# Expert loop: token-index, gather and scatter-index work moved one block further ahead

A Trainium2 kernel in raw Bass, reviewed for correctness before it was run.

## The reference

~~~python
import jax
import jax.numpy as jnp
from jax import lax
import numpy as np
D_MODEL = 1024
BATCH = 1
SEQ = 512
DEPTH = 1
GRID_W = 64
CTX_LEN = 256
RET_HEADS = 4
RET_W = D_MODEL // 2
RET_HEAD_DIM = RET_W // RET_HEADS
MLSTM_HEADS = 4
MLSTM_W = D_MODEL // 2
MLSTM_HEAD_DIM = MLSTM_W // MLSTM_HEADS
MIX_W = RET_W + MLSTM_W
GATE_COLS = 4 * MLSTM_HEADS
IN_COLS = 4 * RET_W + 4 * MLSTM_W + GATE_COLS
CONV_W = 3
CHUNK = 128
ROPE_BASE = 10000.0
N_EXPERTS = 64
TOP_K = 8
N_GROUPS = 8
TOPK_GROUPS = 4
EXPERT_FF = 256
SHARED_FF = 256
ROUTED_SCALE = 2.5
EXPERT_BLOCK = 128
N_MOD = 6
EPS = 1e-6
kernel_name = 'hybrid_retention_mlstm_moe_dit_block'
def rmsnorm(x, g):
    x32 = x.astype(jnp.float32)
    y = x32 * lax.rsqrt(jnp.mean(x32 * x32, axis=-1, keepdims=True) + EPS)
    return (y * g.astype(jnp.float32)).astype(x.dtype)
def modulate(h, shift, scale):
    return h * (1.0 + scale) + shift
def head_norm(t, gain):
    t32 = t.astype(jnp.float32)
    mu = jnp.mean(t32, axis=-1, keepdims=True)
    var = jnp.mean(jnp.square(t32 - mu), axis=-1, keepdims=True)
    y = (t32 - mu) * lax.rsqrt(var + EPS)
    B, H, N, Dh = t.shape
    return y.transpose(0, 2, 1, 3).reshape(B, N, H * Dh) * gain.astype(jnp.float32)
def split_heads(t, n_heads):
    B, N, W = t.shape
    return t.reshape(B, N, n_heads, W // n_heads).transpose(0, 2, 1, 3)
def flip_seq(t):
    return None if t is None else jnp.flip(t, axis=2)
def to_chunks(t):
    B, H, N = t.shape[:3]
    return jnp.moveaxis(t.reshape(B, H, N // CHUNK, CHUNK, *t.shape[3:]), 2, 0)
def from_chunks(t):
    t = jnp.moveaxis(t, 0, 2)
    B, H, nc, C = t.shape[:4]
    return t.reshape(B, H, nc * C, *t.shape[4:])
def rope_tables(rows, cols):
    quarter = RET_HEAD_DIM // 4
    freqs = ROPE_BASE ** (-jnp.arange(quarter, dtype=jnp.float32) / quarter)
    ang = jnp.concatenate([rows[:, None] * freqs, cols[:, None] * freqs], axis=-1)
    return jnp.cos(ang), jnp.sin(ang)
def rope_2d(t, cos, sin):
    half = t.shape[-1] // 2
    t1, t2 = t[..., :half], t[..., half:]
    cos = cos.astype(t.dtype)[None, None]
    sin = sin.astype(t.dtype)[None, None]
    return jnp.concatenate([t1 * cos - t2 * sin, t2 * cos + t1 * sin], axis=-1)
def conv3(t, w, b):
    tp = jnp.pad(t, ((0, 0), (1, 1), (0, 0)))
    return tp[:, :-2] * w[0] + tp[:, 1:-1] * w[1] + tp[:, 2:] * w[2] + b
def retention_scan(q, k, v, log_gamma, s0):
    idx = jnp.arange(CHUNK, dtype=jnp.float32)
    lg = log_gamma[:, None]
    k_decay = jnp.exp((CHUNK - 1 - idx) * lg)[None, :, :, None]
    q_decay = jnp.exp((idx + 1) * lg)[None, :, :, None]
    chunk_decay = jnp.exp(CHUNK * log_gamma)[None, :, None, None]
    rel = idx[:, None] - idx[None, :]
    intra = jnp.where(rel >= 0, jnp.exp(jnp.maximum(rel, 0.0) * lg[:, :, None]), 0.0)[None]
    xs = (to_chunks(k), to_chunks(v)) + (() if q is None else (to_chunks(q),))
    def step(S, blk):
        kb, vb = blk[0], blk[1]
        S_next = S * chunk_decay + jnp.einsum('bhcd,bhce->bhde', kb * k_decay, vb)
        if q is None:
            return S_next, None
        qb = blk[2]
        scores = jnp.einsum('bhid,bhjd->bhij', qb, kb) * intra
        out = (jnp.einsum('bhij,bhje->bhie', scores, vb)
               + jnp.einsum('bhid,bhde->bhie', qb * q_decay, S))
        return S_next, out
    s_fin, outs = lax.scan(step, s0, xs)
    return (None if q is None else from_chunks(outs)), s_fin
def mlstm_scan(q, k, v, i_pre, f_pre, state0):
    idx = jnp.arange(CHUNK)
    causal = (idx[:, None] >= idx[None, :])
    log_f = jax.nn.log_sigmoid(f_pre)
    xs = (to_chunks(k), to_chunks(v), to_chunks(i_pre), to_chunks(log_f)) + (
        () if q is None else (to_chunks(q),))
    def step(carry, blk):
        Cm, n, m = carry
        kb, vb, ib, lfb = blk[0], blk[1], blk[2], blk[3]
        b = jnp.cumsum(lfb, axis=-1)
        b_tot = b[..., -1]
        log_ws = b_tot[..., None] - b + ib
        m_next = jnp.maximum(b_tot + m, jnp.max(log_ws, axis=-1))
        decay_prev = jnp.exp(b_tot + m - m_next)
        ws = jnp.exp(log_ws - m_next[..., None])
        C_next = decay_prev[..., None, None] * Cm + jnp.einsum('bhcd,bhce->bhde', kb * ws[..., None], vb)
        n_next = decay_prev[..., None] * n + jnp.einsum('bhc,bhcd->bhd', ws, kb)
        if q is None:
            return (C_next, n_next, m_next), None
        qb = blk[4]
        log_w = jnp.where(causal, b[..., :, None] - b[..., None, :] + ib[..., None, :], -jnp.inf)
        log_inter = b + m[..., None]
        m_i = jnp.maximum(log_inter, jnp.max(log_w, axis=-1))
        w = jnp.exp(log_w - m_i[..., None])
        inter = jnp.exp(log_inter - m_i)
        scores = jnp.einsum('bhid,bhjd->bhij', qb, kb) * w
        num = (jnp.einsum('bhij,bhje->bhie', scores, vb)
               + inter[..., None] * jnp.einsum('bhid,bhde->bhie', qb, Cm))
        den = jnp.sum(scores, axis=-1) + inter * jnp.einsum('bhid,bhd->bhi', qb, n)
        h = num / jnp.maximum(jnp.abs(den), jnp.exp(-m_i))[..., None]
        return (C_next, n_next, m_next), h
    s_fin, outs = lax.scan(step, state0, xs)
    return (None if q is None else from_chunks(outs)), s_fin
def zero_states(B):
    r = jnp.zeros((B, RET_HEADS, RET_HEAD_DIM, RET_HEAD_DIM), jnp.float32)
    m = (jnp.zeros((B, MLSTM_HEADS, MLSTM_HEAD_DIM, MLSTM_HEAD_DIM), jnp.float32),
         jnp.zeros((B, MLSTM_HEADS, MLSTM_HEAD_DIM), jnp.float32),
         jnp.zeros((B, MLSTM_HEADS), jnp.float32))
    return (r, r, m, m)
def mixer_sublayer(h, rope, init, w_in, log_decay, ret_norm_g, conv_w, conv_b,
                   gate_b, mlstm_norm_g, w_out, with_output):
    B, N, _ = h.shape
    R, M = RET_W, MLSTM_W
    p = h @ w_in
    rq, rk, rv, rg = p[..., :R], p[..., R:2 * R], p[..., 2 * R:3 * R], p[..., 3 * R:4 * R]
    o0 = 4 * R
    mqk = jax.nn.silu(conv3(p[..., o0:o0 + 2 * M], conv_w, conv_b))
    mv = p[..., o0 + 2 * M:o0 + 3 * M]
    mo = p[..., o0 + 3 * M:o0 + 4 * M]
    gates = (p[..., o0 + 4 * M:].astype(jnp.float32) + gate_b.astype(jnp.float32).reshape(-1))
    gates = gates.reshape(B, N, 4, MLSTM_HEADS).transpose(2, 0, 3, 1)
    i_f, f_f, i_b, f_b = gates[0], gates[1], gates[2], gates[3]
    rq = split_heads(rq, RET_HEADS) * (RET_HEAD_DIM ** -0.5)
    rk = split_heads(rk, RET_HEADS)
    if rope is not None:
        rq = rope_2d(rq, *rope)
        rk = rope_2d(rk, *rope)
    rv = split_heads(rv, RET_HEADS)
    mq = split_heads(mqk[..., :M], MLSTM_HEADS)
    mk = split_heads(mqk[..., M:], MLSTM_HEADS) * (MLSTM_HEAD_DIM ** -0.5)
    mv = split_heads(mv, MLSTM_HEADS)
    log_gamma = -jnp.exp(log_decay.astype(jnp.float32))
    qr = rq if with_output else None
    qm = mq if with_output else None
    rs_f, rs_b, ms_f, ms_b = init
    ret_f, rs_f = retention_scan(qr, rk, rv, log_gamma[0], rs_f)
    ret_b, rs_b = retention_scan(flip_seq(qr), flip_seq(rk), flip_seq(rv), log_gamma[1], rs_b)
    ml_f, ms_f = mlstm_scan(qm, mk, mv, i_f, f_f, ms_f)
    ml_b, ms_b = mlstm_scan(flip_seq(qm), flip_seq(mk), flip_seq(mv), flip_seq(i_b), flip_seq(f_b), ms_b)
    states = (rs_f, rs_b, ms_f, ms_b)
    if not with_output:
        return None, states
    ret = head_norm(ret_f + flip_seq(ret_b), ret_norm_g) * jax.nn.silu(rg.astype(jnp.float32))
    mls = head_norm(ml_f + flip_seq(ml_b), mlstm_norm_g) * jax.nn.sigmoid(mo.astype(jnp.float32))
    y = jnp.concatenate([ret, mls], axis=-1).astype(h.dtype) @ w_out
    return y, states
def swiglu(t, wg, wu, wd):
    return (jax.nn.silu(t @ wg) * (t @ wu)) @ wd
def routed_experts(t, eidx, wts, w_gate, w_up, w_down):
    T, D = t.shape
    A = T * TOP_K
    e_flat = eidx.reshape(-1)
    tok_flat = jnp.repeat(jnp.arange(T, dtype=jnp.int32), TOP_K)
    w_flat = wts.reshape(-1)
    order = jnp.argsort(e_flat)
    e_s, tok_s, w_s = e_flat[order], tok_flat[order], w_flat[order]
    sizes = jnp.zeros((N_EXPERTS,), jnp.int32).at[e_flat].add(1)
    starts = jnp.cumsum(sizes) - sizes
    padded = (sizes + EXPERT_BLOCK - 1) // EXPERT_BLOCK * EXPERT_BLOCK
    pends = jnp.cumsum(padded)
    pstarts = pends - padded
    dest = pstarts[e_s] + (jnp.arange(A, dtype=jnp.int32) - starts[e_s])
    P = -(-(A + N_EXPERTS * (EXPERT_BLOCK - 1)) // EXPERT_BLOCK) * EXPERT_BLOCK
    NB = P // EXPERT_BLOCK
    buf_tok = jnp.zeros((P,), jnp.int32).at[dest].set(tok_s)
    buf_w = jnp.zeros((P,), t.dtype).at[dest].set(w_s)
    block_e = jnp.clip(jnp.searchsorted(pends, jnp.arange(NB, dtype=jnp.int32) * EXPERT_BLOCK,
                                        side='right'), 0, N_EXPERTS - 1)
    def body(y, blk):
        tok, wb, e = blk
        xb = t[tok]
        hb = jax.nn.silu(xb @ w_gate[e]) * (xb @ w_up[e])
        return y.at[tok].add((hb @ w_down[e]) * wb[:, None]), None
    y, _ = lax.scan(body, jnp.zeros_like(t),
                    (buf_tok.reshape(NB, EXPERT_BLOCK), buf_w.reshape(NB, EXPERT_BLOCK), block_e))
    return y
def moe_ffn(h, w_router, router_bias, w_gate, w_up, w_down, ws_gate, ws_up, ws_down):
    B, N, D = h.shape
    T = B * N
    t = h.reshape(T, D)
    scores = jax.nn.sigmoid((t @ w_router).astype(jnp.float32))
    sel = scores + router_bias.astype(jnp.float32)
    grp = lax.top_k(sel.reshape(T, N_GROUPS, N_EXPERTS // N_GROUPS), 2)[0].sum(-1)
    _, gidx = lax.top_k(grp, TOPK_GROUPS)
    gmask = jax.nn.one_hot(gidx, N_GROUPS, dtype=jnp.float32).sum(1) > 0
    emask = jnp.repeat(gmask, N_EXPERTS // N_GROUPS, axis=1)
    _, eidx = lax.top_k(jnp.where(emask, sel, -jnp.inf), TOP_K)
    wts = jnp.take_along_axis(scores, eidx, axis=1)
    wts = wts / jnp.sum(wts, axis=-1, keepdims=True) * ROUTED_SCALE
    routed = routed_experts(t, eidx, wts.astype(t.dtype), w_gate, w_up, w_down)
    shared = swiglu(t, ws_gate, ws_up, ws_down)
    return (routed + shared).reshape(B, N, D)
def setup_inputs(seed: int = 0) -> dict:
    key = jax.random.key(seed)
    ks = jax.random.split(key, 24)
    f32 = jnp.float32
    def nrm(k, shape, scale):
        return jax.random.normal(k, shape, f32) * scale
    D = D_MODEL
    decay_base = jnp.asarray(np.log(-np.log(1.0 - 2.0 ** (-5.0 - np.arange(RET_HEADS)))), dtype=f32)
    fb = jnp.linspace(3.0, 6.0, MLSTM_HEADS, dtype=f32)
    zb = jnp.zeros((MLSTM_HEADS,), f32)
    gate_base = jnp.stack([zb, fb, zb, fb])
    return {
        'x': nrm(ks[0], (BATCH, SEQ, D), 1.0),
        'c': nrm(ks[1], (BATCH, D), 1.0),
        'ctx': nrm(ks[2], (BATCH, CTX_LEN, D), 1.0),
        'c_ctx': nrm(ks[3], (D,), 1.0),
        'w_mod': nrm(ks[4], (DEPTH, D, N_MOD * D), D ** -0.5),
        'b_mod': nrm(ks[5], (DEPTH, N_MOD * D), 0.02),
        'norm_g': 1.0 + nrm(ks[6], (DEPTH, 4, D), 0.05),
        'w_in': nrm(ks[7], (DEPTH, D, IN_COLS), D ** -0.5),
        'ret_log_decay': decay_base[None, None, :] + nrm(ks[8], (DEPTH, 2, RET_HEADS), 0.1),
        'ret_norm_g': 1.0 + nrm(ks[9], (DEPTH, RET_W), 0.05),
        'mlstm_conv_w': nrm(ks[10], (DEPTH, CONV_W, 2 * MLSTM_W), CONV_W ** -0.5),
        'mlstm_conv_b': nrm(ks[11], (DEPTH, 2 * MLSTM_W), 0.02),
        'mlstm_gate_b': gate_base[None] + nrm(ks[12], (DEPTH, 4, MLSTM_HEADS), 0.1),
        'mlstm_norm_g': 1.0 + nrm(ks[13], (DEPTH, MLSTM_W), 0.05),
        'w_out': nrm(ks[14], (DEPTH, MIX_W, D), MIX_W ** -0.5),
        'w_router': nrm(ks[15], (DEPTH, D, N_EXPERTS), D ** -0.5),
        'router_bias': nrm(ks[16], (DEPTH, N_EXPERTS), 0.01),
        'w_gate': nrm(ks[17], (DEPTH, N_EXPERTS, D, EXPERT_FF), D ** -0.5),
        'w_up': nrm(ks[18], (DEPTH, N_EXPERTS, D, EXPERT_FF), D ** -0.5),
        'w_down': nrm(ks[19], (DEPTH, N_EXPERTS, EXPERT_FF, D), EXPERT_FF ** -0.5),
        'ws_gate': nrm(ks[20], (DEPTH, D, SHARED_FF), D ** -0.5),
        'ws_up': nrm(ks[21], (DEPTH, D, SHARED_FF), D ** -0.5),
        'ws_down': nrm(ks[22], (DEPTH, SHARED_FF, D), SHARED_FF ** -0.5),
    }
def reference(x, c, ctx, c_ctx, w_mod, b_mod, norm_g, w_in, ret_log_decay, ret_norm_g,
              mlstm_conv_w, mlstm_conv_b, mlstm_gate_b, mlstm_norm_g, w_out, w_router,
              router_bias, w_gate, w_up, w_down, ws_gate, ws_up, ws_down):
    B, N, D = x.shape
    ROWS = N // GRID_W
    rows = jnp.repeat(jnp.arange(ROWS, dtype=jnp.float32), GRID_W)
    cols = jnp.tile(jnp.arange(GRID_W, dtype=jnp.float32), ROWS)
    rope = rope_tables(rows, cols)
    for l in range(DEPTH):
        last = l == DEPTH - 1
        mod = (jax.nn.silu(c) @ w_mod[l] + b_mod[l]).reshape(B, N_MOD, D)
        sh1, sc1, g1, sh2, sc2, g2 = [mod[:, i][:, None, :] for i in range(N_MOD)]
        mod_c = (jax.nn.silu(c_ctx) @ w_mod[l] + b_mod[l]).reshape(N_MOD, D)
        csh1, csc1, cg1, csh2, csc2, cg2 = [mod_c[i] for i in range(N_MOD)]
        mix_params = (w_in[l], ret_log_decay[l], ret_norm_g[l], mlstm_conv_w[l], mlstm_conv_b[l],
                      mlstm_gate_b[l], mlstm_norm_g[l], w_out[l])
        h_ctx = modulate(rmsnorm(ctx, norm_g[l, 0]), csh1, csc1)
        y_ctx, ctx_states = mixer_sublayer(h_ctx, None, zero_states(ctx.shape[0]), *mix_params,
                                           with_output=not last)
        h_lat = modulate(rmsnorm(x, norm_g[l, 0]), sh1, sc1)
        y_lat, _ = mixer_sublayer(h_lat, rope, ctx_states, *mix_params, with_output=True)
        x = x + g1 * rmsnorm(y_lat, norm_g[l, 1])
        moe_params = (w_router[l], router_bias[l], w_gate[l], w_up[l], w_down[l],
                      ws_gate[l], ws_up[l], ws_down[l])
        if not last:
            ctx = ctx + cg1 * rmsnorm(y_ctx, norm_g[l, 1])
            hc = modulate(rmsnorm(ctx, norm_g[l, 2]), csh2, csc2)
            ctx = ctx + cg2 * rmsnorm(moe_ffn(hc, *moe_params), norm_g[l, 3])
        h = modulate(rmsnorm(x, norm_g[l, 2]), sh2, sc2)
        x = x + g2 * rmsnorm(moe_ffn(h, *moe_params), norm_g[l, 3])
    return x
_drawn_inputs = setup_inputs
def setup_inputs(seed=0):
    import zlib
    import numpy as np
    out = dict(_drawn_inputs(seed))
    spreads = {}
    factors = {'mlstm_conv_b': 6.794}
    for name, (base, spread) in spreads.items():
        noise = np.random.default_rng([zlib.crc32(name.encode()), seed]).standard_normal(out[name].shape)
        drawn = base * np.exp(spread * noise) if base else spread * noise
        out[name] = jnp.asarray(drawn.astype(out[name].dtype))
    for name, factor in factors.items():
        out[name] = (out[name] * factor).astype(out[name].dtype)
    return out
~~~

## The kernel before

This version passed the check below.

Parts that the change does not touch are left out, as marked.

~~~python
from contextlib import ExitStack
import numpy as np
import concourse.bass as bass
from concourse import mybir
F32 = mybir.dt.float32
I32 = mybir.dt.int32
U32 = mybir.dt.uint32
ALU = mybir.AluOpType
ACT = mybir.ActivationFunctionType
AX = mybir.AxisListType
P = 128
D = 1024
KD = D // P
SEQ, CTX = 512, 256
TL, TC = SEQ // P, CTX // P
H = 4
HD = 128
W = H * HD
CHUNKS = TL + TC
GRID_W = 64
NE, TOPK, NG = 64, 8, 8
FF = 256
ROUTED_SCALE = 2.5
EPS = 1e-6
SCALE = HD ** -0.5
BIG = 1e30
U = 3
MAX_BLOCKS = NE + SEQ * TOPK // P - 1
ITERS = -(-MAX_BLOCKS // U)
LIST = U * ITERS + 3
CODES = NE + 1
LEVELS = SEQ // P
SMALL = P // 2
TRASH = SEQ
CONST = {}
_at = 0
for _name, _n in [("ident", P), ("iota", P), ("iota64", P), ("ones", P), ("le", P), ("lt", P), ("relp", P), ("reln", P),
                  ("negf", P), ("negb", P), ("ge", P), ("p", 1), ("rp", 1), ("p1", 1), ("rp1", 1),
                  ("trash", 1), ("half", 1), ("slot", 1), ("tok1", TL), ("eps", 1), ("sel", H * P), ("cos", TL * 64), ("sin", TL * 64)]:
    CONST[_name] = (_at, _at + _n)
    _at += _n
NCONST = _at
def constants():
    c = np.zeros((P, NCONST), np.float32)
    p = np.arange(P, dtype=np.float32)[:, None]
    m = np.arange(P, dtype=np.float32)[None, :]
    def put(name, v):
        a, b = CONST[name]
        c[:, a:b] = v
    put("ident", np.eye(P))
    put("iota", np.broadcast_to(m, (P, P)))
    put("iota64", np.broadcast_to(m % 64, (P, P)))
    put("ones", 1.0)
    put("le", p <= m)
    put("lt", p < m)
    put("ge", p >= m)
    put("relp", np.maximum(m - p, 0))
    put("reln", np.maximum(p - m, 0))
    put("negf", np.where(m >= p, 0.0, BIG))
    put("negb", np.where(m <= p, 0.0, BIG))
    put("p", p)
    put("rp", P - 1 - p)
# ... lines 63 to 104 left out
IN_SLABS = {4: 5 * W, 5: 6 * W, 6: W, 7: 2 * W, 8: 4 * W, 9: 0, 10: 3 * W, 11: 7 * W}
SLABS = 20
NSLOT = 3
NBANK = 6
def build(nc, t, out, upto=5):
    ctx = ExitStack()
    with ctx:
        def sb(name, shape, dt=F32):
            return ctx.enter_context(nc.sbuf_tensor(name, shape, dt))
        def sem(name):
            return ctx.enter_context(nc.semaphore(name))
        h_dram = nc.dram_tensor("h_rows", (SEQ, D), F32, kind="Internal").ap()
        y_dram = nc.dram_tensor("y_rows", (SEQ + P, D), F32, kind="Internal").ap()
        m_dram = nc.dram_tensor("mod_rows", (4, D), F32, kind="Internal").ap()
        CT = sb("CT", [P, NCONST])
        X = sb("X", [P, TL, D])
        RING = sb("RING", [P, U * 6144])
        PR = sb("PR", [P, 24600])
        ST = sb("ST", [P, 2056])
        DM = sb("DM", [P, H, P])
        VECT = sb("VECT", [P, 72])
        CC = sb("CC", [P, 2, KD])
        MM = sb("MM", [P, 2, 16])
        MODA = sb("MODA", [P, 2, KD])
        SS = sb("SS", [P, 6])
        RST = sb("RST", [P, 6])
        WG = sb("WG", [P, KD, 16])
        GT = sb("GT", [P, CHUNKS, 16])
        COL = sb("COL", [P, 12, 16])
        LG = sb("LG", [P, 8])
        RARG = sb("RARG", [P, 3, 8])
        RDEC = sb("RDEC", [P, 3, 8])
        DPB = sb("DPB", [P, H, 12])
        GB = sb("GB", [4, 4])
        MST = sb("MST", [4, 2, 8])
        DEN = sb("DEN", [P, 8])
        IDX = sb("IDX", [P, U, 3], U32)
        WCOL = sb("WCOL", [P, U, 1])
        TOK = sb("TOK", [P, U, 1])
        RHS = sb("RHS", [P, U, TL, 3])
        PS = ctx.enter_context(nc.psum_tensor("PS", [P, 8, 512], F32))
# ... lines 146 to 158 left out
        BLI = CT[0:1, CONST["sel"][0]:CONST["sel"][0] + 4 * LIST + NE + 2].bitcast(I32)
        slab = [ring(s * 4096, 4096).rearrange("p (k n) -> p k n", k=KD) for s in range(NSLOT)]
        HT = ring(12288, 4096).rearrange("p (k n) -> p k n", k=KD)
        HTC = ring(16384, 2048).rearrange("p (k n) -> p k n", k=KD)
        RK = heads(pr(0, 2048))
        RV = heads(pr(2048, 2048))
        MQT = pr(4096, 2048).rearrange("p (h n) -> p h n", h=H)
        MKT = pr(6144, 2048).rearrange("p (h n) -> p h n", h=H)
        MK = heads(pr(8192, 2048))
        RQT = pr(10240, 2048).rearrange("p (h n) -> p h n", h=H)
        RKT = pr(12288, 2048).rearrange("p (h n) -> p h n", h=H)
        MV = heads(pr(14336, 2064), 129)
        RKC = heads(pr(16400, 1024))
        RVC = heads(pr(17424, 1024))
        MVC = heads(pr(18448, 1032), 129)
        MKC = heads(pr(19480, 1024))
        RG = pr(20504, 2048).rearrange("p (t n) -> p t n", t=TL)
        MO = pr(22552, 2048).rearrange("p (t n) -> p t n", t=TL)
        MKTC = pr(10240, 1024).rearrange("p (h n) -> p h n", h=H)
        XN = pr(12288, 6144).rearrange("p (t n) -> p t n", t=6)
        XC = pr(4096, 2048).rearrange("p (t n) -> p t n", t=TC)
        VEC = ring(0, P, 72)
        MODROW = ST[0:2, 0:2048]
        ACC = ST[:, 0:1024].rearrange("p (b n) -> p b n", b=2)
        RQS = ST[:, 1024:2048].rearrange("p (b n) -> p b n", b=2)
# ... lines 184 to 210 left out
        with nc.Block() as block:
# ... lines 212 to 233 left out
            @block.gpsimd
            def _(pool):
                pool.wait_ge(ps_full, at["xcT", KD - 1] + 1)
                nc.gpsimd.memset(MV[:, :, :, HD:HD + 1], 1.0)
                nc.gpsimd.memset(MVC[:, :, :, HD:HD + 1], 1.0)
# ... lines 239 to 317 left out
            def _(dve):
# ... lines 319 to 345 left out
                for n, (what, _, i) in enumerate(jobs):
# ... lines 347 to 361 left out
                    elif what in ("mk", "mkc", "mq"):
                        dve.wait_ge(ps_full, n + 1)
                        N = CTX if what == "mkc" else SEQ
# ... lines 365 to 394 left out
            def _(pe):
                pe.wait_ge(ld_const, 16)
                pe.wait_ge(ld_vec, 16 * 6)
                for n, (what, s, i) in enumerate(jobs):
# ... lines 399 to 422 left out
                    elif what in ("mk", "mkc", "mq"):
                        evacuated(pe, at["xcT", KD - 1])
                        h = HTC if what == "mkc" else HT
                        N = CTX if what == "mkc" else SEQ
# ... lines 427 to 449 left out
        UNITS = 2 * CHUNKS
        STEPS = CHUNKS
# ... lines 452 to 459 left out
        KINDS = {
# ... lines 461 to 472 left out
        GR = rows4(0, 3072).rearrange("p (k n) -> p k n", k=4)
        BB = rows4(3072, 1536).rearrange("p (d n) -> p d n", d=2)
        AR = rows4(4608, 1536).rearrange("p (d n) -> p d n", d=2)
        AA = rows4(6144, 1536).rearrange("p (d n) -> p d n", d=2)
        TT = ring(7680, 1536)
        LF = rows4(9216, 1536).rearrange("p (d n) -> p d n", d=2)
        ZF = rows4(10752, 1536).rearrange("p (d n) -> p d n", d=2)
# ... lines 480 to 482 left out
        DPE = sb("DPE", [4, 12])
        OR = ring(12288, 2048).rearrange("p (t h n) -> p t h n", t=TL, h=H)
        OM = ring(14336, 2048).rearrange("p (t h n) -> p t h n", t=TL, h=H)
        PT = ring(16384, 512).rearrange("p (h n) -> p h n", h=H)
        KDB = ring(16896, 512).rearrange("p (h n) -> p h n", h=H)
        ZE = ring(17408, 512).rearrange("p (h n) -> p h n", h=H)
        PT2 = ring(17920, 512).rearrange("p (h n) -> p h n", h=H)
        KWB = ring(9216, 512).rearrange("p (h n) -> p h n", h=H)
        TI = ring(9728, 516).rearrange("p (a n) -> p a n", a=2)
        ND = ring(10752, 516)
        SR = ST[:, 0:1024].rearrange("p (d h n) -> p d h n", d=2, h=H)
        SM = ST[:, 1024:2056].rearrange("p (d h n) -> p d h n", d=2, h=H)
# ... lines 495 to 504 left out
        with nc.Block() as block:
# ... lines 506 to 509 left out
            @block.gpsimd
            def _(pool):
                nc.gpsimd.memset(TT, 0.0).then_inc(tt_zero, 1)
            @block.scalar
# ... lines 514 to 751 left out
        WO = ring(0, 8192).rearrange("p (k n) -> p k n", k=KD)
        WR = ring(8192, 512).rearrange("p (k n) -> p k n", k=KD)
        RB = ring(8704, NE)
        SHG = pr(0, 2048).rearrange("p (k n) -> p k n", k=KD)
        SHU = pr(2048, 2048).rearrange("p (k n) -> p k n", k=KD)
        SHD = pr(4096, 2048).rearrange("p (c n) -> p c n", c=2)
        HT2 = pr(6144, 4096).rearrange("p (k n) -> p k n", k=KD)
        BC = pr(10240, 4096).rearrange("p (m n) -> p m n", m=4)
        YN = pr(14336, 1024)
        YT = pr(15360, 1024).rearrange("p (k n) -> p k n", k=KD)
        TB = pr(16384, 1024)
        HP = pr(17408, 2048).rearrange("p (b n) -> p b n", b=2)
        GAIN = pr(19456, 1024)
        FOLD = [ring(8768, 1024), ring(9792, 1024), ring(10816, 1024), ring(16384, 1024), ring(17408, 1024), ST[:, 0:1024], ST[:, 1024:2048]]
        SHS = ST[:, 0:512].rearrange("p (b n) -> p b n", b=2)
        SHH = ST[:, 512:1024].rearrange("p (b n) -> p b n", b=2)
        SHT = ST[:, 1024:1536].rearrange("p (b c n) -> p b c n", b=2, c=2)
        SHY = pr(14336, 2048).rearrange("p (b n) -> p b n", b=2)
        ZERO = pr(16384, 1024)
        RWL = pr(22520, 2080).rearrange("p (t l c w) -> p t l c w", t=TL, l=LEVELS, w=2)
        RWLc = pr(22520, 2080).rearrange("p (t c w) -> p t c w", t=TL, w=2)
        BNS = ring(11840, 48).rearrange("p (j n) -> p j n", n=6)
        MVR = ring(11888, 16).rearrange("p (j n) -> p j n", n=2)
# ... lines 775 to 777 left out
        SC = rt(0, 256).rearrange("p (t e) -> p t e", t=TL)
        SEL = rt(256, 64)
        SELM = rt(320, 64)
        REP = rt(384, 64)
        MSK = rt(448, 256).rearrange("p (t e) -> p t e", t=TL)
        WGT = rt(704, 256).rearrange("p (t e) -> p t e", t=TL)
        M8 = rt(960, 64)
        GRP = rt(1024, 12)
        G8 = rt(1036, 12)
        GRR = rt(1048, 12)
        GMK = rt(1060, 8)
        GNEG = rt(1068, 8)
        T8 = rt(1076, 8)
        WS = rt(1084, 2)
        CNT = rt(1090, 4)
        PEND = rt(1096, 1)
        CMP = rt(1100, LIST)
        CMP2 = rt(1200, LIST)
        NTOK = rt(1300, 1)
        JST = rt(1302, 4 * LIST + 2 + NE)
        BLF = pr(19456, 6 * LIST, 1).rearrange("p (a n) -> p a n", a=6)
# ... lines 799 to 803 left out
        y_st2 = sem("c_yst2")
        sc_done = sem("sc_done")
        msk_ok, rank_full, cnt_full, cmp_in, cmp_ok, list_full, pend_full, bl_ok = (sem("c_" + n) for n in (
            "msk", "rankf", "cntf", "cmpin", "cmp", "listf", "pendf", "bl"))
# ... lines 808 to 834 left out
        with nc.Block() as block:
# ... lines 836 to 857 left out
            @block.gpsimd
            def _(pool):
                pool.wait_ge(ld_gain, 32)
                for i in range(TL):
                    nc.gpsimd.tensor_tensor(RG[:, i], RG[:, i], GAIN[:, 0:W], ALU.mult)
                    nc.gpsimd.tensor_tensor(MO[:, i], MO[:, i], GAIN[:, W:2 * W], ALU.mult).then_inc(gated, 1)
                pool.wait_ge(zero_ok, 1)
                for lo in (0, SMALL):
                    pool.dma_start(y_dram[TRASH + lo:TRASH + lo + SMALL, :], ZERO[lo:lo + SMALL]).then_inc(sc_done, 16)
                pool.wait_ge(sc_done, 32)
            @block.scalar
            def _(act):
# ... lines 870 to 908 left out
            def _(dve):
# ... lines 910 to 994 left out
                o(nc.vector.tensor_copy(PEND[0:NE], PS[0:NE, 7, 1:2]))
                o(nc.vector.tensor_scalar(CMP[0:NE, :], const("iota", NE)[:, 0:LIST], PEND[0:NE], None, ALU.is_ge))
                o(nc.vector.tensor_tensor(PEND[0:NE], PEND[0:NE], CNT[0:NE, 0:1], ALU.subtract))
                nc.vector.scalar_tensor_tensor(out=CMP2[0:NE, :], in0=const("iota", NE)[:, 0:LIST], scalar=PEND[0:NE], in1=CMP[0:NE, :],
                                               op0=ALU.is_ge, op1=ALU.subtract).then_inc(cmp_ok, 1)
                dve.wait_ge(list_full, 1)
                o(nc.vector.tensor_copy(JST[0:1, :], PS[0:1, 7, 2:4 + 4 * LIST + NE]))
                e_j, st_j, n_j, slot_j = (JST[0:1, m * LIST:(m + 1) * LIST] for m in range(4))
                total = JST[0:1, 4 * LIST:4 * LIST + 1]
                code, expert, small, slot, level, full = (BLF[:, m, :] for m in range(6))
                o(nc.vector.tensor_tensor(level, const("iota", 1)[:, 0:LIST], st_j, ALU.subtract))
                o(nc.vector.tensor_scalar(level, level, float(LEVELS - 1), None, ALU.min))
                nc.vector.scalar_tensor_tensor(out=code, in0=level, scalar=float(CODES), in1=e_j, op0=ALU.mult, op1=ALU.add)
# ... lines 1008 to 1010 left out
                o(nc.vector.tensor_scalar(small, full, float(SMALL), None, ALU.is_le))
                o(nc.vector.tensor_copy(BLI[:, 0:4 * LIST], BLF[:, 0:4, :].rearrange("p a n -> p (a n)")))
                nc.vector.tensor_scalar(BLI[:, 4 * LIST:4 * LIST + NE + 1], JST[0:1, 4 * LIST + 1:], 1.0, None, ALU.add)
                o(nc.vector.tensor_scalar(full[:, 0:ITERS], const("iota", 1)[:, 0:ITERS], float(U), total, ALU.mult, ALU.is_lt))
                o(nc.vector.reduce_sum(full[:, ITERS:ITERS + 1], full[:, 0:ITERS], AX.X))
                nc.vector.tensor_copy(BLI[:, 4 * LIST + NE + 1:], full[:, ITERS:ITERS + 1]).then_inc(bl_ok, 1)
                dve.wait_ge(bl_ok, 1)
                nc.vector.memset(pr(0, 1024 * U), 0.0)
# ... lines 1019 to 1021 left out
            def _(pe):
# ... lines 1023 to 1104 left out
                pe.wait_ge(cmp_ok, 1)
                nc.tensor.matmul(PS[0:1, 7, 2:2 + LIST], const("ones", NE)[:, 0:1], CMP[0:NE, :], start=True, stop=True)
                nc.tensor.matmul(PS[0:1, 7, 2 + LIST:2 + 2 * LIST], CNT[0:NE, 0:1], CMP[0:NE, :], start=True, stop=True)
                nc.tensor.matmul(PS[0:1, 7, 2 + 2 * LIST:2 + 3 * LIST], NTOK[0:NE, 0:1], CMP2[0:NE, :], start=True, stop=True)
                nc.tensor.matmul(PS[0:1, 7, 2 + 3 * LIST:2 + 4 * LIST], const("slot", NE), CMP2[0:NE, :], start=True, stop=True)
                nc.tensor.matmul(PS[0:1, 7, 2 + 4 * LIST:3 + 4 * LIST], CNT[0:NE, 0:1], const("ones", NE)[:, 0:1], start=True, stop=True)
                nc.tensor.matmul(PS[0:1, 7, 3 + 4 * LIST:4 + 4 * LIST + NE], CNT[0:NE, 0:1], const("lt", NE)[:, 0:NE + 1], start=True, stop=True).then_inc(list_full, 1)
        if upto == 3:
            return
        XB = pr(0, 1024 * U).rearrange("p (u n) -> p u n", u=U)
        XBT = pr(3072, 1024 * U).rearrange("p (u k n) -> p u k n", u=U, k=KD)
        YB = pr(6144, 1024 * U).rearrange("p (u n) -> p u n", u=U)
        OH = pr(9216, 512).rearrange("p (t n) -> p t n", t=TL)
        SG = pr(14336, FF * U).rearrange("p (u n) -> p u n", u=U)
        HB = pr(15104, FF * U).rearrange("p (u n) -> p u n", u=U)
        HBT = pr(15872, FF * U).rearrange("p (u n) -> p u n", u=U)
        EQ = pr(16640, U)
        EQ2 = pr(16644, U)
        WSLOT = RING.rearrange("p (s n) -> p s n", n=2048)
# ... lines 1124 to 1126 left out
        y_half = y_dram.rearrange("r (s n) -> (r s) n", s=2)
        CODE, EXPERT, SMALLS, SLOT, BEFORE1 = (m * LIST for m in range(5))
        def entry(eng, what, j, hi):
            return eng.value_load(BLI[0:1, bass.ds(j + what, 1)], min_val=0, max_val=hi)
        w_ld = [[sem(f"{name}_ld{u}") for u in range(U)] for name, *_ in weights]
        x_ld = [sem(f"x_ld{u}") for u in range(U)]
        gu_full = sem("e_guf")
        gu_arrived, down_arrived = sem("gu_arrived"), sem("down_arrived")
        act_round, dve_round, pe_round = (sem(n + "_round") for n in ("act", "dve", "pe"))
        rhs_ok, oh_ok, idx_full, eq_ok, idx_ok, xT_full, xT_out = (sem("e_" + n) for n in (
            "rhs", "oh", "idxf", "eq", "idx", "xTf", "xTo"))
        silu2_ok, hid2_ok, h2T_full, h2T_out, y_full, y_act, y_dve = (sem("e_" + n) for n in (
# ... lines 1139 to 1141 left out
        def rounds(eng):
            return eng.snap(eng.value_load(BLI[0:1, 4 * LIST + NE + 1:4 * LIST + NE + 2], min_val=1, max_val=ITERS))
        with nc.Block() as block:
            @block.sync
# ... lines 1146 to 1170 left out
                    down_complete((u - 2) % U, count if u != 1 else count + (-16))
                for u in range(U):
                    for m in range(3 if u < U - 1 else 2):
                        load(m, u, u)
                for u in range(U - 1):
                    gu_complete(u, 16)
                down_complete(0, 16)
                with sp.Fori(1, NE // U) as i:
                    for u in range(U):
                        step(i * U + u, u, i * 16 + (16 if u else 0))
                step(NE - 1, 0, 16 * ((NE - 2) // U + 1))
                sp.wait_ge(y_full, blocks_before(NE - U))
                load(2, NE - 1, 0)
                gu_complete(0, 16 * ((NE - 1) // U + 1))
                down_complete(2, 16 * ((NE - 2) // U + 1))
                down_complete(0, 16 * ((NE - 1) // U + 1))
            @block.gpsimd
            def _(pool):
                def gather(j, u, v):
                    small = pool.snap(entry(pool, SMALLS, j, 1))
                    pool.wait_ge(idx_ok, v)
                    pool.sem_inc(gather_go, 1)
                    with pool.If(small > 0):
                        nc.gpsimd.indirect_dma_start(
                            out=XB[0:SMALL, u], out_offset=None, in_=h_dram,
                            in_offset=bass.IndirectOffsetOnAxis(ap=IDX[0:SMALL, u, 0:1], axis=0)).then_inc(x_ld[u], 16)
                    with pool.Else():
                        nc.gpsimd.indirect_dma_start(
                            out=XB[:, u], out_offset=None, in_=h_dram,
                            in_offset=bass.IndirectOffsetOnAxis(ap=IDX[:, u, 0:1], axis=0)).then_inc(x_ld[u], 16)
                for u in range(U):
                    gather(u, u, u + 1)
                n_rounds = rounds(pool)
                with pool.Fori(0, ITERS) as i:
                    with pool.If(i < n_rounds):
                        for u in range(U):
                            pool.wait_ge(xT_full, i * U + (u + 1))
                            gather(i * U + (u + 3), u, i * U + (u + 4))
                            small = pool.snap(entry(pool, SMALLS, i * U + u, 1))
                            pool.wait_ge(y_act, i * U + (u + 2))
                            pool.wait_ge(y_dve, i * U + (u + 1))
                            pool.wait_ge(sidx_ok, i * U + (u + 1))
                            pool.wait_ge(sc_done, i * (16 * U) + 16 * (u + 2))
                            pool.sem_inc(scatter_go, 1)
                            with pool.If(small > 0):
                                nc.gpsimd.indirect_dma_start(
                                    out=y_half, out_offset=bass.IndirectOffsetOnAxis(ap=IDX[:, u, 2:3], axis=0),
                                    in_=YB[:, u, 0:512], in_offset=None, compute_op=ALU.add).then_inc(sc_done, 16)
                            with pool.Else():
                                nc.gpsimd.indirect_dma_start(
                                    out=y_dram, out_offset=bass.IndirectOffsetOnAxis(ap=IDX[:, u, 1:2], axis=0),
                                    in_=YB[:, u], in_offset=None, compute_op=ALU.add).then_inc(sc_done, 16)
                        pool.sem_inc(scatter_go, 1)
                pool.wait_ge(sc_done, n_rounds * (16 * U) + 32)
                pool.wait_ge(x_ld[U - 1], n_rounds * 16 + 16)
            @block.scalar
            def _(act):
                def silu(j, u, v):
                    small = act.snap(entry(act, SMALLS, j, 1))
                    act.wait_ge(gu_full, v + 1)
                    with act.If(small > 0):
                        nc.scalar.activation(SG[:, u, 0:P], PS[:, 0, 0:P], ACT.Silu).then_inc(silu2_ok, 1)
                    with act.Else():
                        nc.scalar.activation(SG[:, u], PS[:, 0, 0:FF], ACT.Silu).then_inc(silu2_ok, 1)
                def xT_evacuate(u, v):
                    act.wait_ge(xT_full, v)
                    for half in range(2):
                        ins = nc.scalar.copy(XBT[:, u, half * 4:half * 4 + 4, :], PS[:, 2 + half, :].rearrange("p (k n) -> p k n", k=4))
                    ins.then_inc(xT_out, 1)
                act.sem_inc(y_act, 1)
                xT_evacuate(0, 1)
                silu(0, 0, 1)
                xT_evacuate(1, 2)
                n_rounds = rounds(act)
                with act.Fori(0, ITERS) as i:
                    with act.If(i < n_rounds):
                        for u in range(U):
                            silu(i * U + (u + 1), (u + 1) % U, i * U + (u + 2))
                            xT_evacuate((u + 2) % U, i * U + (u + 3))
                            small = act.snap(entry(act, SMALLS, i * U + u, 1))
                            act.wait_ge(sc_done, i * (16 * U) + 16 * (u + 1))
                            act.wait_ge(y_full, i * U + (u + 2))
                            with act.If(small > 0):
                                nc.scalar.copy(YB[:, u, 0:512], PS[:, 6, :]).then_inc(y_act, 1)
                            with act.Else():
                                nc.scalar.copy(YB[:, u, 0:512], PS[:, 6, :]).then_inc(y_act, 1)
                        act.sem_inc(act_round, 1)
            @block.vector
            def _(dve):
                def one_hot(j, u, v):
                    code = entry(dve, CODE, j, CODES * LEVELS - 1)
                    nc.vector.tensor_copy(RHS[:, u, :, 0:2], RWLc[:, :, bass.ds(code, 1), :].rearrange("p t c w -> p t (c w)")).then_inc(rhs_ok, 1)
                    small = entry(dve, SMALLS, j, 1)
                    slots = CT[:, bass.ds(small * P + CONST["iota"][0], P)]
                    dve.wait_ge(rhs_ok, v)
                    for c in range(TL):
                        ins = nc.vector.tensor_scalar(OH[:, c], slots, RHS[:, u, c, 0:1], None, ALU.is_equal)
                    ins.then_inc(oh_ok, 1)
                def indices(u, v):
                    dve.wait_ge(idx_full, v)
                    nc.vector.tensor_scalar(IDX[:, u, 0:1], PS[:, 5, 1:2], 1.0, 0.0, ALU.subtract, ALU.max)
                    nc.vector.tensor_copy(WCOL[:, u], PS[:, 5, 0:1])
                    nc.vector.tensor_copy(TOK[:, u], PS[:, 5, 1:2]).then_inc(idx_ok, 1)
                def scatter_index(u, v):
                    dve.wait_ge(idx_ok, v)
                    nc.vector.tensor_scalar(EQ[:, u:u + 1], TOK[:, u], 0.0, const("trash"), ALU.is_equal, ALU.mult).then_inc(eq_ok, 1)
                    dve.wait_ge(eq_ok, v + v + (-1))
                    nc.vector.tensor_scalar(EQ2[:, u:u + 1], EQ[:, u:u + 1], 2.0, const("half"), ALU.mult, ALU.add).then_inc(eq_ok, 1)
                    nc.vector.tensor_scalar(IDX[:, u, 1:2], TOK[:, u], 1.0, EQ[:, u:u + 1], ALU.subtract, ALU.add)
                    dve.wait_ge(eq_ok, v + v)
                    nc.vector.tensor_scalar(IDX[:, u, 2:3], TOK[:, u], 2.0, EQ2[:, u:u + 1], ALU.mult, ALU.add).then_inc(sidx_ok, 1)
                def hidden(j, u, v):
                    small = dve.snap(entry(dve, SMALLS, j, 1))
                    with dve.If(small > 0):
                        dve.wait_ge(silu2_ok, v)
                        nc.vector.scalar_tensor_tensor(out=HB[:, u, 0:P], in0=SG[:, u, 0:P], scalar=WCOL[:, u], in1=PS[:, 0, P:2 * P],
                                                       op0=ALU.mult, op1=ALU.mult).then_inc(hid2_ok, 1)
                    with dve.Else():
                        dve.wait_ge(silu2_ok, v)
                        nc.vector.scalar_tensor_tensor(out=HB[:, u], in0=SG[:, u], scalar=WCOL[:, u], in1=PS[:, 0, FF:2 * FF],
                                                       op0=ALU.mult, op1=ALU.mult).then_inc(hid2_ok, 1)
                for u in range(U):
                    one_hot(u, u, u + 1)
                    indices(u, u + 1)
                hidden(0, 0, 1)
                n_rounds = rounds(dve)
                with dve.Fori(0, ITERS) as i:
                    with dve.If(i < n_rounds):
                        for u in range(U):
                            small = dve.snap(entry(dve, SMALLS, i * U + u, 1))
                            dve.wait_ge(sc_done, i * (16 * U) + 16 * (u + 1))
                            scatter_index(u, i * U + (u + 1))
                            one_hot(i * U + (u + 3), u, i * U + (u + 4))
                            with dve.If(small > 0):
                                dve.wait_ge(h2T_full, i * U + (u + 1))
                                nc.vector.tensor_copy(HBT[:, u, 0:P], PS[:, 4, 0:P]).then_inc(h2T_out, 1)
                            with dve.Else():
                                dve.wait_ge(h2T_full, i * U + (u + 1))
                                nc.vector.tensor_copy(HBT[:, u], PS[:, 4, 0:FF]).then_inc(h2T_out, 1)
                            hidden(i * U + (u + 1), (u + 1) % U, i * U + (u + 2))
                            indices(u, i * U + (u + 4))
                            with dve.If(small > 0):
                                dve.sem_inc(y_dve, 1)
                            with dve.Else():
                                dve.wait_ge(y_full, i * U + (u + 2))
                                nc.vector.tensor_copy(YB[:, u, 512:1024], PS[:, 7, :]).then_inc(y_dve, 1)
                        dve.sem_inc(dve_round, 1)
            @block.tensor
            def _(pe):
                def slots(u, v, first=False):
                    if not first:
                        pe.wait_ge(idx_ok, v + (-1))
                    pe.wait_ge(oh_ok, v)
                    for c in range(TL):
                        last = nc.tensor.matmul(PS[:, 5, 0:2], OH[:, c], RHS[:, u, c, 1:3], start=c == 0, stop=c == TL - 1)
                    last.then_inc(idx_full, 1)
                def transpose_x(u, arrived):
                    pe.wait_ge(x_ld[u], arrived)
                    for k in range(KD):
                        last = nc.tensor.transpose(PS[:, 2 + k // 4, (k % 4) * P:(k % 4 + 1) * P], XB[:, u, k * P:(k + 1) * P], ident)
                    last.then_inc(xT_full, 1)
                def gate_up_small(u, s):
                    for k in range(KD):
                        for c in range(2):
                            last = nc.tensor.matmul(PS[c * SMALL:(c + 1) * SMALL, 0, 0:FF], XBT[:, u, k, 0:SMALL],
                                                    WSLOT[:, 3 * s:3 * s + 2, k * FF + c * P:k * FF + (c + 1) * P], start=k == 0, stop=k == KD - 1)
                    last.then_inc(gu_full, 1)
                def down_small(u, s):
                    for c in range(2):
                        for half in range(2):
                            last = nc.tensor.matmul(PS[half * SMALL:(half + 1) * SMALL, 6, :], HBT[:, u, c * SMALL:(c + 1) * SMALL],
                                                    WSLOT[:, 3 * s + 2, c * 1024 + half * 512:c * 1024 + (half + 1) * 512], start=c == 0, stop=c == 1)
                    last.then_inc(y_full, 1)
                def by_slot(slot, products, u):
                    with pe.If(slot < 1):
                        products(u, 0)
                    with pe.Else():
                        with pe.If(slot < 4):
                            products(u, 1)
                        with pe.Else():
                            products(u, 2)
                def gate_up(j, u, v):
                    small = pe.snap(entry(pe, SMALLS, j, 1))
                    slot = pe.snap(entry(pe, SLOT, j, 3 * (U - 1)))
                    expert = pe.snap(entry(pe, EXPERT, j, NE - 1))
                    pe.wait_ge(gu_arrived, expert + 1)
                    with pe.If(small > 0):
                        pe.wait_ge(xT_out, v)
                        by_slot(slot, gate_up_small, u)
                    with pe.Else():
                        pe.wait_ge(xT_out, v)
                        for k in range(KD):
                            last = nc.tensor.matmul(PS[:, 0, :], XBT[:, u, k, :], WSLOT[:, bass.ds(slot, 2), k * FF:(k + 1) * FF],
                                                    start=k == 0, stop=k == KD - 1)
                        last.then_inc(gu_full, 1)
                pe.sem_inc(gu_full, 1)
                pe.sem_inc(y_full, 1)
                for u in range(U):
                    slots(u, u + 1, first=u == 0)
                transpose_x(0, 16)
                gate_up(0, 0, 1)
                transpose_x(1, 16)
                n_rounds = rounds(pe)
                with pe.Fori(0, ITERS) as i:
                    with pe.If(i < n_rounds):
                        for u in range(U):
                            small = pe.snap(entry(pe, SMALLS, i * U + u, 1))
                            slot = pe.snap(entry(pe, SLOT, i * U + u, 3 * (U - 1)))
                            expert = pe.snap(entry(pe, EXPERT, i * U + u, NE - 1))
                            pe.wait_ge(hid2_ok, i * U + (u + 1))
                            gate_up(i * U + (u + 1), (u + 1) % U, i * U + (u + 2))
                            with pe.If(small > 0):
                                nc.tensor.transpose(PS[:, 4, 0:P], HB[:, u, 0:P], ident).then_inc(h2T_full, 1)
                            with pe.Else():
                                for c in range(2):
                                    last = nc.tensor.transpose(PS[:, 4, c * P:(c + 1) * P], HB[:, u, c * P:(c + 1) * P], ident)
                                last.then_inc(h2T_full, 1)
                            transpose_x((u + 2) % U, i * 16 + (32 if u else 16))
                            slots(u, i * U + (u + 4))
                            pe.wait_ge(down_arrived, expert + 1)
                            pe.wait_ge(y_act, i * U + (u + 1))
                            with pe.If(small > 0):
                                pe.wait_ge(h2T_out, i * U + (u + 1))
                                by_slot(slot, down_small, u)
                            with pe.Else():
                                pe.wait_ge(h2T_out, i * U + (u + 1))
                                for half in range(2):
                                    for c in range(2):
                                        last = nc.tensor.matmul(PS[:, 6 + half, :], HBT[:, u, c * P:(c + 1) * P],
                                                                WSLOT[:, bass.ds(slot + 2, 1), c * 1024 + half * 512:c * 1024 + (half + 1) * 512],
                                                                start=c == 0, stop=c == 1)
                                last.then_inc(y_full, 1)
                        pe.sem_inc(pe_round, 1)
        if upto == 4:
            return
        YL = ring(0, TL * D).rearrange("p (t n) -> p t n", t=TL)
        TB2 = pr(0, 2 * D).rearrange("p (b n) -> p b n", b=2)
        RF = pr(2 * D, 2 * TL).rearrange("p (t n) -> p t n", n=2)
        yl_ld = [sem(f"yl_ld{i}") for i in range(TL)]
        fin_sq, fin_sd, fin_ok, out_st = (sem(n) for n in ("fin_sq", "fin_sd", "fin_ok", "out_st"))
        with nc.Block() as block:
            @block.sync
            def _(sp):
                for i in range(TL):
                    sp.dma_start(YL[:, i], y_dram[i * P:(i + 1) * P, :]).then_inc(yl_ld[i], 16)
                for i in range(TL):
                    sp.wait_ge(fin_ok, i + 1)
                    sp.dma_start(out[0, i * P:(i + 1) * P, :], X[:, i]).then_inc(out_st, 16)
                sp.wait_ge(out_st, 16 * TL)
            @block.scalar
            def _(act):
# ... lines 1422 to 1436 left out
NAMES = ["x", "c", "ctx", "c_ctx", "w_mod", "b_mod", "norm_g", "w_in", "ret_log_decay", "ret_norm_g", "mlstm_conv_w",
         "mlstm_conv_b", "mlstm_gate_b", "mlstm_norm_g", "w_out", "w_router", "router_bias", "w_gate", "w_up", "w_down",
         "ws_gate", "ws_up", "ws_down"]
def kernel(**inputs):
# ... lines 1441 to 1446 left out
    for name in NAMES + ["consts"]:
        a = constants() if name == "consts" else _np.ascontiguousarray(inputs[name])
        arrays[f"in_{name}"] = a
        args[name] = nc.dram_tensor(f"in_{name}", a.shape, _mybir.dt.from_np(a.dtype), kind="ExternalInput").ap()
    out = nc.dram_tensor("out_0", (1, SEQ, D), F32, kind="ExternalOutput").ap()
# ... lines 1452 to 1455 left out
~~~

## The change

The routed-expert loop selects each block's tokens with a one-hot matmul, turns the result into row indices, gathers the rows, and scatters the weighted result back. The change runs token selection and the gather four blocks ahead instead of three, so the gather for block j+4 is issued before the scatter of block j. The prologue gains one selection and one gather for block 3, and one scatter-index for block 0. On the vector engine the wait for an earlier scatter moves behind the work that feeds the matmuls, and the block list grows by one entry.

~~~diff
--- before.py
+++ after.py
@@ -26,9 +26,9 @@
 BIG = 1e30
 U = 3
 MAX_BLOCKS = NE + SEQ * TOPK // P - 1
 ITERS = -(-MAX_BLOCKS // U)
-LIST = U * ITERS + 3
+LIST = U * ITERS + 4
 CODES = NE + 1
 LEVELS = SEQ // P
 SMALL = P // 2
 TRASH = SEQ
@@ -1199,14 +1199,16 @@
                             out=XB[:, u], out_offset=None, in_=h_dram,
                             in_offset=bass.IndirectOffsetOnAxis(ap=IDX[:, u, 0:1], axis=0)).then_inc(x_ld[u], 16)
                 for u in range(U):
                     gather(u, u, u + 1)
+                pool.wait_ge(xT_full, 1)
+                gather(U, 0, U + 1)
                 n_rounds = rounds(pool)
                 with pool.Fori(0, ITERS) as i:
                     with pool.If(i < n_rounds):
                         for u in range(U):
-                            pool.wait_ge(xT_full, i * U + (u + 1))
-                            gather(i * U + (u + 3), u, i * U + (u + 4))
+                            pool.wait_ge(xT_full, i * U + (u + 2))
+                            gather(i * U + (u + 4), (u + 1) % U, i * U + (u + 5))
                             small = pool.snap(entry(pool, SMALLS, i * U + u, 1))
                             pool.wait_ge(y_act, i * U + (u + 2))
                             pool.wait_ge(y_dve, i * U + (u + 1))
                             pool.wait_ge(sidx_ok, i * U + (u + 1))
@@ -1222,8 +1224,9 @@
                                     in_=YB[:, u], in_offset=None, compute_op=ALU.add).then_inc(sc_done, 16)
                         pool.sem_inc(scatter_go, 1)
                 pool.wait_ge(sc_done, n_rounds * (16 * U) + 32)
                 pool.wait_ge(x_ld[U - 1], n_rounds * 16 + 16)
+                pool.wait_ge(x_ld[0], n_rounds * 16 + 32)
             @block.scalar
             def _(act):
                 def silu(j, u, v):
                     small = act.snap(entry(act, SMALLS, j, 1))
@@ -1292,24 +1295,28 @@
                 for u in range(U):
                     one_hot(u, u, u + 1)
                     indices(u, u + 1)
                 hidden(0, 0, 1)
+                scatter_index(0, 1)
+                one_hot(U, 0, U + 1)
+                indices(0, U + 1)
                 n_rounds = rounds(dve)
                 with dve.Fori(0, ITERS) as i:
                     with dve.If(i < n_rounds):
                         for u in range(U):
                             small = dve.snap(entry(dve, SMALLS, i * U + u, 1))
-                            dve.wait_ge(sc_done, i * (16 * U) + 16 * (u + 1))
-                            scatter_index(u, i * U + (u + 1))
-                            one_hot(i * U + (u + 3), u, i * U + (u + 4))
+                            ahead = (u + 1) % U
+                            one_hot(i * U + (u + 4), ahead, i * U + (u + 5))
                             with dve.If(small > 0):
                                 dve.wait_ge(h2T_full, i * U + (u + 1))
                                 nc.vector.tensor_copy(HBT[:, u, 0:P], PS[:, 4, 0:P]).then_inc(h2T_out, 1)
                             with dve.Else():
                                 dve.wait_ge(h2T_full, i * U + (u + 1))
                                 nc.vector.tensor_copy(HBT[:, u], PS[:, 4, 0:FF]).then_inc(h2T_out, 1)
                             hidden(i * U + (u + 1), (u + 1) % U, i * U + (u + 2))
-                            indices(u, i * U + (u + 4))
+                            dve.wait_ge(sc_done, i * (16 * U) + 16 * (u + 1))
+                            scatter_index(ahead, i * U + (u + 2))
+                            indices(ahead, i * U + (u + 5))
                             with dve.If(small > 0):
                                 dve.sem_inc(y_dve, 1)
                             with dve.Else():
                                 dve.wait_ge(y_full, i * U + (u + 2))
@@ -1369,8 +1376,9 @@
                     slots(u, u + 1, first=u == 0)
                 transpose_x(0, 16)
                 gate_up(0, 0, 1)
                 transpose_x(1, 16)
+                slots(0, U + 1)
                 n_rounds = rounds(pe)
                 with pe.Fori(0, ITERS) as i:
                     with pe.If(i < n_rounds):
                         for u in range(U):
@@ -1385,9 +1393,9 @@
                                 for c in range(2):
                                     last = nc.tensor.transpose(PS[:, 4, c * P:(c + 1) * P], HB[:, u, c * P:(c + 1) * P], ident)
                                 last.then_inc(h2T_full, 1)
                             transpose_x((u + 2) % U, i * 16 + (32 if u else 16))
-                            slots(u, i * U + (u + 4))
+                            slots((u + 1) % U, i * U + (u + 5))
                             pe.wait_ge(down_arrived, expert + 1)
                             pe.wait_ge(y_act, i * U + (u + 1))
                             with pe.If(small > 0):
                                 pe.wait_ge(h2T_out, i * U + (u + 1))
~~~

## The check

The check is the build for the chip, then a run in the instruction-level simulator with its race detector on. The run must end, and the outputs must be finite and agree with the reference within bounds. The ways it can end:

A. it passes
B. a data race: two accesses to the same memory (SBUF, PSUM or DRAM) that nothing orders, a PSUM bank conflict among them
C. a semaphore race: a wait that different increments can meet, or an increment or clear that is not ordered with a wait and can change what the wait sees
D. deadlock or hang: instructions wait on each other for ever, whether the build finds the cycle, the simulator stops, or the run times out
E. NaN or inf turns up in an output or on the way
F. wrong values: finite, but they differ from the reference by more than the check allows
G. a read of memory that was never written or still holds another tile's data, or an access out of bounds
H. the build refuses the kernel: no space, an operand or instruction that the hardware rules do not allow, or a check of the builder such as low-precision accumulation
I. the chip stops the program with an error

## The review, before the run

Let j = i*U+u be the block of a trip; ITERS = 32.

**List size.** The largest entry read is 31*3+2+4 = 99, and LIST is now 100.
- `CMP` covers rt 1100–1200 and `CMP2` 1200–1300, just short of `NTOK` at 1300.
- `JST` ends at 1768. The code defining `rt` is not shown, but the end moves by only four columns.
- `BLI` needs 466 of the 512 `sel` columns. The bank 7 row ends at 468 of 512. `BLF` needs 600 of GAIN's 1024.
- Entry 99 is filled like the other entries past the total: its level is clipped to 3 and its code is at most 259.

**Counts.**
- `one_hot`, `slots` and `indices` run for v = 1..4 in the prologue, then v = j+5. `rhs_ok`, `oh_ok`, `idx_full` and `idx_ok` all agree with that.
- `scatter_index` runs for v = 1, then j+2. The `eq_ok` waits of 2v-1 and 2v match two increments per call. Pool's wait of `sidx_ok` ≥ j+1 matches block j.
- With n rounds, 3n+4 blocks are gathered. Slot 0 gets n+2 gathers, covered by `pool.wait_ge(x_ld[0], n_rounds * 16 + 32)`. Slot 2 gets n+1, covered by the old wait. Slot 1 gets n+1, and PE waits for the last of them.

**XB.** Gather j+4 overwrites slot (j+1)%3. `pool.wait_ge(xT_full, i * U + (u + 2))` means block j+1 has been transposed. The prologue gather of block 3 waits for `xT_full` ≥ 1. The `x_ld` targets in `transpose_x` remain right.

**IDX columns 1 and 2.** At trip j, DVE writes block j+1's scatter indices over those of block j-2. `sc_done` starts at 32, so 16(j+1) is exactly the completion of scatter j-2. Scatters are serialized by Pool's own wait, so no later scatter can satisfy it early.

**IDX column 0.** Gather j+1 finishes before its transposes. PE issues `slots` for block j+4 later, and DVE waits on that `idx_full`.

**WCOL and TOK.** `hidden` for j+1 and `scatter_index(ahead, ...)` both precede `indices(ahead, ...)`, so block j+1's values are consumed before block j+4 replaces them.

**OH and RHS.** `one_hot` for j+4 follows `indices` of block j+3, which waited for the previous reader of the single OH buffer. RHS[ahead] was last read by `slots` of block j+1, already finished.

**The moved `sc_done` wait.**
- HBT[u] is now written before that wait. `h2T_full` ≥ j+1 comes from a PE transpose issued after down j-1, so the down product of j-3 has finished reading.
- The YB upper half is still written after the wait.
- ACT has its own `sc_done` wait.

**PSUM.**
- Bank 5 is guarded by `idx_ok` ≥ v-1.
- Bank 7 of block j-1 is read before DVE's trip-j one-hot, and PE waits for that one-hot and for `h2T_out` before down j.
- Banks 0, 2, 3 and 4 keep their guards.

**Deadlock.**
- Prologue: PE `slots(0, U + 1)` needs the one-hot after `hidden(0)`, which needs `silu(0)` and `gate_up(0)`; PE issued the latter earlier.
- Loop: Pool's gather j+4 needs DVE trip j. That needs scatter j-2 and PE's trip-j slots. PE's slots follow the transpose of block j+2, gathered at Pool trip j-2 or in the prologue.
- Every edge points backward. `gather_go` rises no later per block than before, so a hidden waiter in the sync engine would not starve.

**Least trusted place.** The last instruction of `scatter_index(ahead, ...)` reads TOK[ahead], and `indices(ahead, ...)` overwrites it with no completion wait on that reader. Formerly `one_hot`'s `rhs_ok` wait lay between them. This is a write after a read on the same engine, two DVE instructions apart. The Trainium skill's VectorE page calls a same-engine read-after-write unsafe, but the skill's PSUM page says the DVE queue is strict FIFO. An earlier read should therefore stay ahead of the later write.

**Numerics.** Operands and accumulation order are unchanged.

Chances: A 86%, B 5%, C 2%, D 3%, E 0.5%, F 1.5%, G 1%, H 1%, I 0%.
Forecast: A.

## The result

The version failed with a data race.

~~~text
RaceCondition: Single-core race (core 0)
WRITE(TOK) without proper synchronization with prior op READ(TOK) which is DVE instruction #732, but this WRITE is only synchronized with DVE instructions through #730.
Prior Instruction I-4501 : DVE TensorScalarPtr wait:S[e_eq]>=R[DVE_tmp_4493] out=[dt.uint32@IDX_set+5:[[9, 128], [1, 1]]] in=[dt.float32@TOK_set+1:[[3, 128], [1, 1]], 2, dt.float32@PR_set+16645:[[24600, 128], [1, 1]]] op0=AluOpType.mult reverse0=False op1=AluOpType.add reverse1=False apply_transpose=False is_tensor_scalar_addr=False is_scalar_tensor_tensor=False is_tensor_tensor_scan=False negate_second_output=False  update:S[e_sidx]++1
Current Instruction I-4505 : DVE TensorCopy out=[dt.float32@TOK_set+1:[[3, 128], [1, 1]]] in=[dt.float32@PS_set+2561:[[4096, 128], [1, 1]]]  update:S[e_idx]++1
  Fi
~~~

## The repair

A later version passed the same check. Against the failing version:

~~~diff
--- before.py
+++ after.py
@@ -1276,18 +1276,19 @@
                     nc.vector.tensor_copy(TOK[:, u], PS[:, 5, 1:2]).then_inc(idx_ok, 1)
                 def scatter_index(u, v):
                     dve.wait_ge(idx_ok, v)
                     nc.vector.tensor_scalar(EQ[:, u:u + 1], TOK[:, u], 0.0, const("trash"), ALU.is_equal, ALU.mult).then_inc(eq_ok, 1)
                     dve.wait_ge(eq_ok, v + v + (-1))
                     nc.vector.tensor_scalar(EQ2[:, u:u + 1], EQ[:, u:u + 1], 2.0, const("half"), ALU.mult, ALU.add).then_inc(eq_ok, 1)
                     nc.vector.tensor_scalar(IDX[:, u, 1:2], TOK[:, u], 1.0, EQ[:, u:u + 1], ALU.subtract, ALU.add)
                     dve.wait_ge(eq_ok, v + v)
                     nc.vector.tensor_scalar(IDX[:, u, 2:3], TOK[:, u], 2.0, EQ2[:, u:u + 1], ALU.mult, ALU.add).then_inc(sidx_ok, 1)
+                    dve.wait_ge(sidx_ok, v)
                 def hidden(j, u, v):
                     small = dve.snap(entry(dve, SMALLS, j, 1))
                     with dve.If(small > 0):
                         dve.wait_ge(silu2_ok, v)
                         nc.vector.scalar_tensor_tensor(out=HB[:, u, 0:P], in0=SG[:, u, 0:P], scalar=WCOL[:, u], in1=PS[:, 0, P:2 * P],
                                                        op0=ALU.mult, op1=ALU.mult).then_inc(hid2_ok, 1)
                     with dve.Else():
                         dve.wait_ge(silu2_ok, v)
                         nc.vector.scalar_tensor_tensor(out=HB[:, u], in0=SG[:, u], scalar=WCOL[:, u], in1=PS[:, 0, FF:2 * FF],
~~~

## Why

The two instructions in the message can be identified from their addresses. The read has output `IDX_set+5`, and 5 = 1*3 + 2, so it is column 2 of slot 1. Its scalar is at `PR_set+16645`, which is `EQ2[:, 1:2]`, since `EQ2 = pr(16644, U)`. It updates `S[e_sidx]`. It is therefore the last instruction of `scatter_index` for slot 1, and it reads `TOK[:, 1]`.

The write goes to `TOK_set+1` from `PS_set+2561`. That is 5*512 + 1, which is `PS[:, 5, 1:2]`, and it updates `S[e_idx]`. It is the last instruction of `indices` for slot 1: `nc.vector.tensor_copy(TOK[:, u], PS[:, 5, 1:2]).then_inc(idx_ok, 1)`.

In the loop body slot 1 is `ahead` when u = 0. The changed lines run

`scatter_index(ahead, i * U + (u + 2))`
`indices(ahead, i * U + (u + 5))`

with nothing between them. The last DVE increment that the vector engine waits for is `dve.wait_ge(eq_ok, v + v)`, which covers the `EQ2` instruction. Two later instructions also read TOK: the one that writes `IDX[:, u, 1:2]` and the one that writes `IDX[:, u, 2:3]`. If the tool counts consecutive vector instructions, `EQ2` is #730 and these are #731 and #732. That fits "only synchronized with DVE instructions through #730".

`indices` itself waits only for `dve.wait_ge(idx_full, v)`. That semaphore comes from PE `slots`, which waits for `oh_ok` and `idx_ok` but never for `sidx_ok`. So no chain leads from these two TOK reads to the TOK write.

Before the change the loop ran `scatter_index(u, ...)`, then `one_hot(...)`, then much else, then `indices(u, ...)`. `one_hot` issues an RHS copy that increments `rhs_ok`, and then executes `dve.wait_ge(rhs_ok, v)`. That copy comes later in the engine than the TOK reads, so waiting for it covered them too. The ordering was a by-product of waits meant for other data: this one for RHS, and PE's wait in `slots` for the `oh_ok` that `one_hot` raises, which precedes `idx_full`. The change moved `one_hot` ahead of `scatter_index` in the loop and lost both. The new prologue keeps the order `scatter_index(0, 1)`, `one_hot(U, 0, U + 1)`, `indices(0, U + 1)` and stays covered.

WCOL does not suffer in the same way. `hidden` reads `WCOL` for `ahead` before `scatter_index`, so the `eq_ok` waits inside `scatter_index` cover that read.

The repair is one line at the end of `scatter_index`: `dve.wait_ge(sidx_ok, v)`. Each call increments `sidx_ok` once, on its last instruction. The calls use v = 1 and then j+2, where j = i*U + u, so the wait is for exactly the call's own increment. It covers the last two TOK reads before `indices` can write. It is a real ordering and no mere silencing of the check. In the prologue it is redundant, because the `rhs_ok` wait follows there.

The repair touches nothing else, and the version with it passed. The list length, gather lead, `x_ld` counts and moved `sc_done` wait therefore did not fail the check. The message is cut off at its end. The count of vector instructions puts the race on the first pass of `Fori`: #732 is the last instruction of `scatter_index` there.

## On a chip

Nothing shown measures a write after a read between two vector instructions on the chip. The Trainium skill's VectorE page measures stale results only for a read after a write with no wait, and says one intervening vector instruction removes them; here two instructions stand between the last TOK read and the TOK write in a strict FIFO queue. Harm therefore looks unlikely, but that is inferred and not run.

## The review in hindsight

The review found the exact place. It wrote that `indices(ahead, ...)` overwrites TOK "with no completion wait on that reader" and that "Formerly `one_hot`'s `rhs_ok` wait lay between them." It then closed the suspicion with "An earlier read should therefore stay ahead of the later write", gave B 5% and forecast A.

That step answered a different question. It argued from how the engine's queue behaves, while the check includes a race detector that wants an ordering. The review assumed without checking that program order on one engine counts as such an ordering.

The code gave a warning. `scatter_index` already waits on the vector engine's own `idx_ok` and `eq_ok`, so this kernel orders same-engine reads after writes by semaphore there. In the version that passed, every loop path from the TOK reads to the TOK write went through a wait on a later vector increment, and after the change none did for the last two reads. The paragraph on WCOL and TOK likewise rested on "precede" for both, though the `eq_ok` waits cover the WCOL read and the first TOK read but not the last two.

## What to carry to other kernels

When code on one engine is reordered, list the waits that stood between each pair of accesses to a reused buffer, including waits meant for another buffer. On the vector engine a wait on a later instruction's increment also covered the engine's earlier instructions here (DMAs that an engine issues do not complete in such an order), and moving the helper that holds it can remove that cover silently. Treat a write after a read on the same engine as needing a wait under a race detector, and let the helper that reads last wait for its own completion increment.
